# A change to a kernel

A Trainium2 kernel in Tile for eight cores. Each change is traced through the code before it is run; then its result is given, and at the end why.

## The inputs

From the reference program:

~~~python
D_MODEL = 1024
BATCH = 1
SEQ = 256
DEPTH = 2
GRID_W = 64
CTX_LEN = 256
RWKV_HEAD = 64
RWKV_WIDTH = D_MODEL
RWKV_HEADS = RWKV_WIDTH // RWKV_HEAD
LORA_W = 64
LORA_A = 64
LORA_G = 160
GN_EPS = RWKV_HEAD * 1e-5
CONV_CH = D_MODEL
CONV_K = 31
PEER_HEADS = 8
PEER_NKEYS = 128
PEER_EXPERTS = PEER_NKEYS * PEER_NKEYS
PEER_QDIM = 256
PEER_HALF = PEER_QDIM // 2
PEER_TOPK = 16
PEER_CHUNK = 256
N_BRANCH = 2
NORM_EPS = 1e-6
LN_EPS = 1e-5
P_RWKV = 3 * RWKV_WIDTH + 2 * LORA_W + 2 * LORA_A + LORA_G
P_CONV = 2 * CONV_CH
P_GATE = N_BRANCH * D_MODEL
P_IN = P_RWKV + P_CONV + P_GATE
RWKV_SPLITS = (RWKV_WIDTH, 2 * RWKV_WIDTH, 3 * RWKV_WIDTH,
               3 * RWKV_WIDTH + LORA_W, 3 * RWKV_WIDTH + 2 * LORA_W,
               3 * RWKV_WIDTH + 2 * LORA_W + LORA_A, 3 * RWKV_WIDTH + 2 * LORA_W + 2 * LORA_A)
kernel_name = 'hybrid_rwkv7_conformer_peer_flow_block'
~~~

The reference program's inputs, by name, type and shape, before any split over the cores:

~~~text
x: bfloat16 [1, 256, 1024]
c: bfloat16 [1, 1024]
ctx: bfloat16 [1, 256, 1024]
c_ctx: bfloat16 [1024]
ada_w: bfloat16 [2, 1024, 6144]
ada_b: bfloat16 [2, 6144]
norm1_g: bfloat16 [2, 1024]
norm2_g: bfloat16 [2, 1024]
w_in: bfloat16 [2, 1024, 7584]
shift_mu: bfloat16 [2, 2, 3488]
w0: bfloat16 [2, 2, 1024]
w2: bfloat16 [2, 2, 64, 1024]
a0: bfloat16 [2, 2, 1024]
a2: bfloat16 [2, 2, 64, 1024]
g2: bfloat16 [2, 160, 1024]
k_k: bfloat16 [2, 1024]
k_a: bfloat16 [2, 1024]
r_k: bfloat16 [2, 16, 64]
lnx_g: bfloat16 [2, 1024]
lnx_b: bfloat16 [2, 1024]
w_oA: bfloat16 [2, 1024, 1024]
conv_w: bfloat16 [2, 31, 1024]
cnorm_g: bfloat16 [2, 1024]
cnorm_b: bfloat16 [2, 1024]
w_oB: bfloat16 [2, 1024, 1024]
gate_b: bfloat16 [2, 2048]
w_out: bfloat16 [2, 1024, 1024]
w_q: bfloat16 [2, 1024, 2048]
sub_keys: bfloat16 [2, 8, 2, 128, 128]
peer_u: bfloat16 [2, 16384, 1024]
peer_v: bfloat16 [2, 16384, 1024]
final_g: bfloat16 [1024]
~~~

## The kernel

This version passes the check below. Parts that the changes do not touch are left out, as marked.

~~~python
import contextlib
import heapq
import numpy as np
import concourse.bass as bass
import concourse.tile as tile
from concourse import mybir
from concourse.kernels.custom_comms.mesh import (
    tile_mesh_allgather_device,
    tile_mesh_alltoall_device,
)
F = mybir.dt.float32
R = mybir.dt.float32r
B = mybir.dt.bfloat16
H = mybir.dt.float16
U32 = mybir.dt.uint32
AF = mybir.ActivationFunctionType
OP = mybir.AluOpType
AX = mybir.AxisListType
GROUPS = [list(range(8))]
CD2 = float(np.exp(-0.5)) / 2
ALL8 = ("core_a", "core_b", "hbm")
OSC = 1.0 / 16
def input_shard_spec():
    spec = {nm: (None, ALL8) for nm in ("norm1_g", "norm2_g", "cnorm_g", "cnorm_b", "k_k", "k_a", "lnx_g", "lnx_b")}
    spec.update({nm: (None, None, ALL8) for nm in ("x", "ctx", "w0", "a0", "g2", "w_oA", "conv_w", "w_oB", "w_out", "w_q")})
    spec.update(
        {
# ... lines 28 to 32 left out
            "peer_v": (None, ALL8, None),
            "final_g": (ALL8,),
        }
    )
    return spec
class Sched:
    def __init__(self):
        self.q, self.n, self.when, self.waiting = [], 0, {}, {}
    def start(self, gen, t=0.0, done=None):
        self.n += 1
        heapq.heappush(self.q, (t, self.n, gen, done))
    def fire(self, ev, t):
        self.when[ev] = t
        for tw, n, gen, done in self.waiting.pop(ev, []):
            heapq.heappush(self.q, (max(t, tw), n, gen, done))
    def run(self):
        while self.q:
            t, n, gen, done = heapq.heappop(self.q)
            while True:
                try:
                    r = next(gen)
                except StopIteration:
                    if done:
                        self.fire(done, t)
                    break
                if isinstance(r, tuple):
                    kind, arg = r[0], r[1]
                    if kind == "set":
                        self.fire(arg, t)
                    elif kind == "go":
                        self.start(r[2], t + (r[3] if len(r) > 3 else 0.0), arg)
                    elif arg in self.when:
                        t = max(t, self.when[arg])
                    else:
                        self.waiting.setdefault(arg, []).append((t, n, gen, done))
                        break
                    continue
                t += r
                heapq.heappush(self.q, (t, n, gen, done))
                break
        assert not self.waiting, list(self.waiting)
def kernel(tc, ins, outs):
    nc = tc.nc
    out = outs[0]
    V, S, G, T = nc.vector, nc.scalar, nc.gpsimd, nc.tensor
    pid = nc.sync.partition_id()
    st = {"cp": 0}
    def cp(o, i):
        st["cp"] += 1
        if st["cp"] % 3 == 0:
            V.tensor_copy(o, i)
        else:
            S.copy(o, i)
    p128 = np.arange(128)
    uu, tt = p128 // 64, p128 % 64
    same = (uu[:, None] == uu[None, :]).astype(np.float32)
    before = [(tt[:, None] < tt[None, :]) * same, (tt[:, None] > tt[None, :]) * same]
    incl_m = [(tt[:, None] <= tt[None, :]) * same, (tt[:, None] >= tt[None, :]) * same]
    hsel = np.stack([uu == 0, uu == 1], 1).astype(np.float32)
    parts = [
# ... lines 93 to 99 left out
        ("iota16", np.tile(np.arange(16)[None, :], (128, 1))),
        ("iota128", np.tile(p128[None, :], (128, 1))),
# ... lines 102 to 115 left out
    d_tab = nc.inline_tensor(tab, name="pid_table")
    def allgather(dst, src, stream=None):
        tile_mesh_allgather_device(tc, dst, src, "R p f -> S p R f", replica_groups=GROUPS, stream=stream)
    with contextlib.ExitStack() as es:
        cpool = es.enter_context(tc.sbuf_pool(name="const", bufs=1))
# ... lines 121 to 125 left out
        def ps(shape, dt=F):
            return pp.tile(shape, dt, name="ps", tag="ps")
        def A(shape, dt, name, tag=None, bufs=1):
            return ap.tile(shape, dt, name=name, tag=tag or name, bufs=bufs)
        def W(shape, dt, name, bufs=1, tag=None):
            return tp.tile(shape, dt, name=name, tag=tag or name, bufs=bufs)
        def CT(shape, dt, name):
            return cpool.tile(shape, dt, name=name)
        NCOL = cst.shape[1]
# ... lines 135 to 141 left out
        def put(i, name, src, n, eng):
            r0 = fill[i]
            eng.dma_start(out=pk[i][r0 : r0 + n, 0 : src.shape[-1]], in_=src)
            col[name] = (i, r0)
            fill[i] += n
# ... lines 147 to 150 left out
        def bulk(o, i, window=2, after=None):
            ins_ = nc.sync.dma_start(out=o, in_=i)
            if len(hist) >= window:
                tc.add_manual_dep(ins_.ins, hist[-window].ins.name, mybir.DependencyInfo(mybir.DependencyClass.Sync, mybir.DependencyReason.DATA), reason="bulk window")
            if after is not None:
                tc.add_manual_dep(ins_.ins, after.ins.name, mybir.DependencyInfo(mybir.DependencyClass.Sync, mybir.DependencyReason.DATA), reason="bulk start")
            hist.append(ins_)
# ... lines 158 to 161 left out
        for si, nm in enumerate(("ctx", "x")):
            xin = A([128, 2, 128], B, f"xin{si}", tag=f"ub{si}")
            nc.scalar.dma_start(out=xin[:], in_=ins[nm][0, :, :].rearrange("(q p) n -> p q n", p=128))
            xins.append(xin)
        adag = A([128, 4, 8, 128], B, "adag", tag="gsend")
        adat = [adag[:, i] for i in range(4)] + [A([128, 8, 128], B, f"ada{i}", tag=f"ge{i}")[:] for i in range(8)]
        ada = [adat[0:6], adat[6:12]]
        def load_ada(l, g):
            bulk(ada[l][g], ins["ada_w"][l, :, :].rearrange("(k p) n -> p k n", p=128)[:, :, bass.ds(pb + 1024 * g, 128)])
        sm = ins["shift_mu"][:, :, :].rearrange("l j p -> (l j) p")
        load_ada(0, 0)
        load_ada(0, 1)
        put(1, "ada_b", ins["ada_b"][:, :].rearrange("l (g n) -> (l g) n", n=1024)[:, own], 12, nc.sync)
        for nm in ("norm1_g", "norm2_g"):
            put(1, nm, ins[nm][:, :], 2, nc.gpsimd)
        for nm, o_ in (("mu_k", 1024), ("mu_v", 2048), ("mu_r", 0)):
            put(2, nm, sm[:, bass.ds(pb + o_, 128)], 4, nc.sync)
        put(3, "gate", ins["gate_b"][:, :].rearrange("l (g n) -> (l g) n", n=1024)[:, own], 4, nc.sync)
        put(2, "mu_w", sm[:, 3072:3200], 4, nc.gpsimd)
        put(2, "mu_a", sm[:, 3200:3328], 4, nc.gpsimd)
# ... lines 182 to 189 left out
        put(3, "r_k", ins["r_k"][:, :, :].rearrange("l h n -> l (h n)"), 2, nc.gpsimd)
        put(3, "final_g", ins["final_g"][:].rearrange("(o p) -> o p", o=1), 1, nc.gpsimd)
        put(3, "conv", ins["conv_w"][:, :, :].rearrange("l j p -> (l j) p"), 62, nc.gpsimd)
        cpt = CT([128, 64], F, "cpt")
        SH = CT([128, 2, 4, 128], R, "SH")
# ... lines 195 to 198 left out
        G.memset(Sz[:].bitcast(F), 0.0)
        ident_f = cv("ident")
        ident_b = CT([128, 128], B, "ident_b")
        V.tensor_copy(ident_b[:], ident_f)
        ident_r = CT([128, 128], R, "ident_r")
        V.tensor_copy(ident_r[:], ident_f)
        ident_h = CT([128, 128], H, "ident_h")
        V.tensor_copy(ident_h[:], ident_f)
        hsel_r = CT([128, 2], R, "hsel_r")
        V.tensor_copy(hsel_r[:], cv("hsel"))
        ones2_r = CT([128, 2], R, "ones2_r")
        V.tensor_copy(ones2_r[:], cv("ones2"))
        bm = [CT([128, 128], F, f"nb{d}") for d in range(2)]
        for d in range(2):
# ... lines 213 to 220 left out
        def unpack(i):
            pst = ps([128, 128], B)
            T.transpose(pst[:], pk[i][:], ident_b[:])
            pv[i] = CT([128, 128], F, f"pv{i}")
            V.tensor_copy(pv[i][:], pst[:])
        def C(name, k, n=1):
            i, r0 = col[name]
            return pv[i][:, r0 + k : r0 + k + n]
        xo = [A([128, 256], F, f"xo{s}") for s in range(2)]
        for s in range(2):
            pst = ps([128, 2, 128], B)
            for q in range(2):
                T.transpose(pst[:, q, :], xins[s][:, q, :], ident_b[:])
            V.tensor_copy(xo[s][:], pst[:].rearrange("p q t -> p (q t)"))
        unpack(0)
        sc_f = CT([128, 16], F, "sc_f")
        S.activation(sc_f[:], C("c", 0, 16), AF.Tanh, scale=0.5)
        V.scalar_tensor_tensor(out=sc_f[:], in0=sc_f[:], scalar=1.0, in1=C("c", 0, 16), op0=OP.add, op1=OP.mult)
        sc4 = CT([128, 8, 4], H, "sc4")
# ... lines 240 to 243 left out
        V.tensor_tensor(out=sc4[:, :, 2:4], in0=src, in1=hi_f[:], op=OP.subtract)
# ... lines 245 to 268 left out
        def derived():
            for j, nm in enumerate(("mu_r", "mu_k", "mu_v", "mu_w", "mu_a", "mu_g", "mu_h")):
                V.tensor_reduce(out=omu[:, :, j], in_=C(nm, 0, 4).rearrange("p (l j) -> p l j", j=2), axis=AX.X, op=OP.add)
            V.tensor_scalar(out=omu[:], in0=omu[:], scalar1=-1.0, scalar2=1.0, op0=OP.mult, op1=OP.add)
            V.tensor_scalar(out=kah[:, 0, :], in0=C("k_a", 0, 2), scalar1=0.5, scalar2=None, op0=OP.mult)
            V.tensor_scalar(out=kah[:, 1, :], in0=kah[:, 0, :], scalar1=-1.0, scalar2=1.0, op0=OP.mult, op1=OP.add)
            V.tensor_scalar(out=hb[:, 0:8], in0=C("w0", 0, 8), scalar1=0.5, scalar2=None, op0=OP.mult)
        def behind(name):
            return tc.issue_after(marks[name].ins) if name else contextlib.nullcontext()
        def last_trigger():
            return next(i_ for i_ in reversed(tc.nc.cur_bb.bb.instructions) if "Trigger" in type(i_).__name__)
        def rpow(dst, src_, mul, add, n, sfx):
            t_ = W([128, 8], F, "rp" + sfx)
            V.tensor_scalar(out=t_[:, 0:n], in0=src_, scalar1=mul, scalar2=add, op0=OP.mult, op1=OP.add)
            G.tensor_tensor(out=dst, in0=t_[:, 0:n], in1=mhalf[:, 0:n], op=OP.pow)
        def token_stats(srcs, s, nm):
            n = len(srcs)
            pq = ps([128, 2, n, 2])
            for j in range(2):
                for q, t_ in enumerate(srcs):
                    T.matmul(pq[:, j, q, :], t_[:, j * 128 : (j + 1) * 128], ones2_r[:], start=True, stop=True)
            mine = W([128, 2, n], F, f"{nm}m{s}")
            V.tensor_copy(mine[:], pq[:, :, :, 0])
            every = W([128, 8, 2 * n], F, f"{nm}e{s}")
            allgather(every[:], mine[:].rearrange("p j q -> p (j q)"), stream=f"{nm}{s}")
            yield 2.5
            tot = W([128, 2 * n], F, f"{nm}t{s}")
            V.tensor_reduce(out=tot[:], in_=every[:].rearrange("p r f -> p f r"), axis=AX.X, op=OP.add)
            return tot
        def spread(cols, n, nm):
            rb = W([128, n, 2, 128], R, nm, tag=f"k{n}", bufs=4 if n == 1 else 1)
            V.tensor_copy(rb[:], cols.unsqueeze(3).broadcast_to([128, n, 2, 128]))
            pr = ps([128, n, 256])
            for q in range(n):
                for j in range(2):
                    marks[nm] = T.matmul(pr[:, q, j * 128 : (j + 1) * 128], rb[:, q, j, :], ident_r[:], start=True, stop=True)
            return pr
        def norm_mod(l, wch, s):
            sq = W([128, 256], R, f"nsq{s}")
            S.activation(sq[:], xo[s][:], AF.Square)
            tot = yield from token_stats([sq], s, "n")
            rs = W([128, 1, 2], F, f"rs{s}")
            rpow(rs[:, 0, :], tot[:], 1.0 / 1024, 1e-6, 2, f"{s}")
            yield 1.3
            pr = spread(rs[:], 1, f"nrb{l}{wch}{s}")
            tm = W([128, 256], F, f"ntm{s}", tag=f"nsq{s}")
            V.tensor_tensor(out=tm[:], in0=xo[s][:], in1=pr[:, 0, :], op=OP.mult)
            hm = W([128, 256], H, f"nhm{s}")
            marks[f"hm{l}{wch}{s}"] = S.activation(hm[:], tm[:], AF.Identity, bias=mod[:, l, 3 * wch, s : s + 1], scale=modA[:, l, wch, s : s + 1])
            h = A([128, 8, 256], H, f"h{s}")
            allgather(h[:], hm[:], stream=f"h{s}")
            marks[f"n{l}{wch}{s}"] = last_trigger()
            yield ("set", f"n{l}{wch}{s}")
            yield 4.5
            return h
        NW = 1312
# ... lines 325 to 330 left out
        def load_win(l):
            wi = wp.tile([128, 8, NW], B, name="w_in", tag="w_in")
            wsrc = ins["w_in"][l, :, :].rearrange("(k p) n -> p k n", p=128)
            def piece(nm, sofs, n):
                o = wofs[nm]
                bulk(wi[:, :, o : o + n], wsrc[:, :, sofs : sofs + n] if nm == "lora" else wsrc[:, :, bass.ds(pb + sofs, n)], 1 if l else 2, (marks["hm101"] if "hm101" in marks else marks["q01"]) if l else None)
            return wi, [lambda a_=a_: piece(*a_) for a_ in offs]
        def load_lora(l):
            w = {}
            w["w2"] = wp.tile([128, 128], B, name="w2t", tag="w2t", bufs=2)
            nc.sync.dma_start(out=w["w2"][:], in_=ins["w2"][l, :, :, :].rearrange("d k n -> (d k) n"))
            w["a2"] = wp.tile([128, 128], B, name="a2t", tag="a2t", bufs=2)
            nc.sync.dma_start(out=w["a2"][:], in_=ins["a2"][l, :, :, :].rearrange("d k n -> (d k) n"))
            w["g2"] = wp.tile([128, 2, 128], B, name="g2t", tag="g2t", bufs=2)
            nc.sync.dma_start(out=w["g2"][:, 0, :], in_=ins["g2"][l, 0:128, :])
            nc.sync.dma_start(out=w["g2"][0:32, 1, :], in_=ins["g2"][l, 128:160, :])
            return w
        def load_o(l, w):
            for nm in ("w_oB", "w_oA", "w_out"):
                w[nm] = wp.tile([128, 8, 128], B, name=nm, tag=nm)
                bulk(w[nm][:], ins[nm][l, :, :].rearrange("(k p) n -> p k n", p=128))
        def load_q(l, w):
            w["q"] = wp.tile([128, 8, 256], B, name="w_q", tag="w_q")
            bulk(w["q"][:], ins["w_q"][l, :, :].rearrange("(k p) n -> p k n", p=128))
            skr = W([128, 2, 128], B, "skr")
            nc.sync.dma_start(out=skr[:], in_=ins["sub_keys"][l, 0, :, :, :].rearrange("c n d -> n c d"))
            w["sk"] = wp.tile([128, 2, 128], F, name="skT", tag="skT")
            pst = ps([128, 2, 128], B)
            for c in range(2):
                T.transpose(pst[:, c, :], skr[:, c, :], ident_b[:])
            V.tensor_copy(w["sk"][:], pst[:])
        SET1 = {"sig": "ge0", "at": "ge1", "IN": "ge2", "EX": "ge3", "HT": "ge4", "En": "ge5", "BKT": "ge6", "Uc": "ge7", "Xa": "u0", "WT": "u1", "MbT": "u2", "MkT": "u3"}
        def mix(l, s, w, emit, sinit, prevF, prevL):
            sfx = f"{s}"
            tagn = f"{l}{s}"
            wi = w["in"]
            tg = lambda nm: nm + "0" if s == 0 else SET1.get(nm, nm + "1")
            h = yield from norm_mod(l, 0, s)
            def proj(nm, n=128):
                pz = ps([128, 256])
                for k in range(8):
                    T.matmul(pz[0:n, :], wi[:, k, wofs[nm] : wofs[nm] + n], h[:, k, :], start=(k == 0), stop=(k == 7))
                return pz
            def shifted(nm, j, n=128):
                pz = proj(nm, n)
                z = A([128, 256], F, "z" + nm, tag={"g": "zw", "h": "za"}.get(nm, "z" + nm))
                S.activation(z[0:n, :], pz[0:n, :], AF.Copy, scale=omu[0:n, l, j : j + 1])
                mu = "mu_" + nm
                V.scalar_tensor_tensor(out=z[0:n, 1:256], in0=pz[0:n, 0:255], scalar=C(mu, 2 * l)[0:n], in1=z[0:n, 1:256], op0=OP.mult, op1=OP.add)
                V.scalar_tensor_tensor(out=z[0:n, 0:255], in0=pz[0:n, 1:256], scalar=C(mu, 2 * l + 1)[0:n], in1=z[0:n, 0:255], op0=OP.mult, op1=OP.add)
                return z
            if prevF:
                yield ("wait", prevF)
            if emit:
                gts = A([128, 2, 256], F, "gts" + sfx, tag="gq" + sfx)
                tB = A([128, 256], F, "tB" + sfx)
            else:
                gts = tB = None
            zk = shifted("k", 1)
# ... lines 390 to 398 left out
            sqk = W([128, 256], R, "sqk")
            S.activation(sqk[:], zk[:], AF.Square, scale=C("k_k", l))
            pq = ps([128, 2, 2])
            for j in range(2):
                T.matmul(pq[:, j, :], sqk[:, j * 128 : (j + 1) * 128], hsel_r[:], start=True, stop=True)
            t_ = W([128, 4], F, "kn")
            V.tensor_scalar(out=t_[:], in0=pq[:].rearrange("p j h -> p (j h)"), scalar1=1e-24, scalar2=None, op0=OP.max)
            ki = W([128, 4], F, "ki")
            G.tensor_tensor(out=ki[:], in0=t_[:], in1=mhalf[:, 0:4], op=OP.pow)
            if (l, s) == (1, 0):
                yield ("wait", "sum01")
                with tc.issue_after(marks["sum01"].ins):
                    zv = shifted("v", 2)
            else:
                zv = shifted("v", 2)
            vh = A([128, 256], H, "vh")
# ... lines 415 to 418 left out
            for d in range(2):
# ... lines 420 to 423 left out
                T.matmul(pa_[:], w["a2"][r_, :], ta[r_, :], start=True, stop=True)
                S.activation(sig[:, d, :], pw_[:], AF.Tanh, bias=hb[:, 2 * l + d : 2 * l + d + 1], scale=0.5)
                S.activation(at[:, d, :], pa_[:], AF.Tanh, bias=hb[:, 4 + 2 * l + d : 5 + 2 * l + d], scale=0.5)
            kb_ = W([128, 4, 64], R, "exb", tag="k1", bufs=4)
            V.tensor_copy(kb_[:], ki[:].unsqueeze(2).broadcast_to([128, 4, 64]))
# ... lines 429 to 433 left out
            yield 1.5
            S.activation(sig[:], sig[:], AF.Copy, bias=1.0)
            v4 = lambda t2: t2.rearrange("p (u t) -> p u t", t=64)
            b2 = lambda t2: t2.unsqueeze(1).broadcast_to([128, 2, 256])
            IN = A([128, 2, 256], F, "IN", tag=tg("IN"))
            EX = A([128, 2, 256], F, "EX", tag=tg("EX"))
            HT = A([128, 2, 256], F, "HT", tag=tg("HT"))
# ... lines 441 to 450 left out
            etot = A([128, 2, 4], F, "etot", bufs=2)
            S.activation(etot[:, 0, :].unsqueeze(2), tot0, AF.Exp, scale=-CD2)
            S.activation(etot[:, 1, :].unsqueeze(2), tot1, AF.Exp, scale=-CD2)
            yield 1.5
            Ee, Eh = EX, HT
            S.activation(Ee[:], EX[:], AF.Exp, scale=-CD2)
            En = A([128, 2, 256], F, "En", tag=tg("En"))
            S.activation(En[:], IN[:], AF.Exp, scale=CD2)
            S.activation(Eh[:], HT[:], AF.Exp, scale=-CD2)
            Ei = IN
            if emit:
                S.activation(Ei[:], IN[:], AF.Exp, scale=-CD2)
            kd = A([128, 2, 256], F, "kd")
            S.activation(kd[:], at[:], AF.Identity, scale=kah[:, 0, l : l + 1], bias=kah[:, 1, l : l + 1])
            V.tensor_tensor(out=kd[:], in0=kd[:], in1=b2(zk[:]), op=OP.mult)
            S.activation(at[:], at[:], AF.Copy, scale=0.5, bias=0.5)
            bt = A([128, 2, 256], F, "bt")
            V.tensor_tensor(out=bt[:], in0=at[:], in1=b2(kkt[:]), op=OP.mult)
# ... lines 469 to 489 left out
            def bonus():
# ... lines 491 to 494 left out
                sgh = W([128, 2, 256], H, "sgh")
                S.activation(sgh[:, 0, :], zg[:], AF.Tanh, scale=0.5)
                S.activation(sgh[0:32, 1, :], zh[0:32, :], AF.Tanh, scale=0.5)
                V.tensor_scalar(out=sgh[:, 0, :], in0=sgh[:, 0, :], scalar1=1.0, scalar2=None, op0=OP.add)
                V.tensor_scalar(out=sgh[0:32, 1, :], in0=sgh[0:32, 1, :], scalar1=1.0, scalar2=None, op0=OP.add)
# ... lines 500 to 503 left out
                gl = late["gl"] = A([128, 256], F, "gl", tag=tg("gl"))
                S.activation(gl[:], pg[:], AF.Copy, scale=0.5 * OSC)
                skd = W([128, 256], F, "skd", tag="one")
                V.tensor_tensor(out=skd[:], in0=kd[:, 0, :], in1=kd[:, 1, :], op=OP.add)
                sqb = W([128, 256], R, "sqb", tag="sqk")
                V.scalar_tensor_tensor(out=sqb[:], in0=zr[:], scalar=C("r_k", l), in1=skd[:], op0=OP.mult, op1=OP.mult)
                yield 2.0
                pq = ps([128, 2, 2])
                for j in range(2):
                    T.matmul(pq[:, j, :], sqb[:, j * 128 : (j + 1) * 128], hsel_r[:], start=True, stop=True)
                kb_ = W([128, 4, 64], R, "exb", tag="k1", bufs=4)
                V.tensor_copy(kb_[:], pq[:].rearrange("p j h -> p (j h)").unsqueeze(2).broadcast_to([128, 4, 64]))
                pn = ps([128, 256])
                for j in range(2):
# ... lines 518 to 521 left out
            X = A([128, 4, 4, 64], H, "Xa", tag=tg("Xa"))
            pt = ps([128, 4, 128])
            for dp in range(4):
                T.matmul(pt[:, dp, :], rk[dp // 2][:, dp % 2, 0, :], ident_r[:], start=True, stop=True)
            S.copy(X[:, :, 0:2, :].rearrange("p a h k -> p a (h k)"), pt[:])
            Vt = A([128, 2, 128], H, "Vt", tag=tg("Vt"))
            pt = ps([128, 2, 128])
            for p in range(2):
                T.matmul(pt[:, p, :], vh[:, p * 128 : (p + 1) * 128], ident_h[:], start=True, stop=True)
            S.copy(Vt[:], pt[:])
            NT = A([128, 8, 128], H, "NTa", tag=tg("sig"))
            N = A([128, 8, 128], H, "Na", tag=tg("at"))
# ... lines 534 to 538 left out
            for hd in range(2):
                r_ = slice(64 * hd, 64 * hd + 64)
                for d in range(2):
                    un = slice(4 * hd + 2 * d, 4 * hd + 2 * d + 2)
                    nn = 2 if emit else 1
                    p1 = ps([128, 2, 2, 128])
                    p2 = ps([128, 2, 2, 128])
# ... lines 546 to 559 left out
            BKT = A([128, 2, 4, 128], H, "BKT", tag=tg("BKT"))
            BhT, KhT = BKT[:, 0], BKT[:, 1]
            for srcB, dstB in ((bh, BhT), (kh, KhT)):
                pt = ps([128, 4, 128])
                for dp in range(4):
                    T.matmul(pt[:, dp, :], srcB[:, dp // 2, dp % 2, :], ident_h[:], start=True, stop=True)
                S.copy(dstB, pt[:])
            early = (l, s) == (1, 1)
            if emit:
# ... lines 569 to 577 left out
            for it in range(6):
                nx = "b" if it % 2 == 0 else "a"
                if it < 5:
                    NT2 = A([128, 8, 128], H, "NT" + nx, tag=tg("IN" if nx == "b" else "sig"))
                    if it < 4:
                        N2 = A([128, 8, 128], H, "N" + nx, tag=tg("EX" if nx == "b" else "at"))
                    for g4 in range(2):
                        us = slice(4 * g4, 4 * g4 + 4)
# ... lines 586 to 594 left out
                        yield 0.6
                X2 = A([128, 4, 4, 64], H, "X" + nx, tag=tg("En" if nx == "b" else "Xa"))
                for g2 in range(2):
                    pt = ps([128, 2, 4, 64])
# ... lines 599 to 607 left out
                X = X2
                if it < 5:
                    NT = NT2
                    if it < 4:
                        N = N2
            WT = A([128, 4, 128], R, "WT", tag=tg("WT"))
# ... lines 614 to 626 left out
            for stp in range(4):
                for d in range(2):
                    c = stp if d == 0 else 3 - stp
                    p, u2 = c // 2, c % 2
                    dp = 2 * d + p
                    r_ = slice(64 * u2, 64 * u2 + 64)
                    Sin = sinit[d] if stp == 0 else SH[:, d, stp, :]
                    entry[d][c] = Sin
                    p1 = ps([128, 128])
                    T.matmul(p1[:], WT[:, dp, :], Sin, start=True, stop=True)
                    V.scalar_tensor_tensor(out=Uc[r_, dp, :], in0=p1[r_, :], scalar=-1.0, in1=X[r_, dp, 2:4, :].rearrange("p h v -> p (h v)"), op0=OP.mult, op1=OP.subtract)
                    if stp < 3 or s == 0:
                        So = SH[:, d, stp + 1, :] if stp < 3 else Sfin[:, d, :]
                        p2 = ps([128, 128])
                        T.matmul(p2[:], KhT[r_, dp, :], Vt[r_, p, :], start=True, stop=False)
# ... lines 642 to 675 left out
            yield 2.5
            pq = ps([128, 2, 2, 2])
            for q in range(2):
                for j in range(2):
                    T.matmul(pq[:, q, j, :], o_t[:, q, j * 128 : (j + 1) * 128], hsel_r[:], start=True, stop=True)
            ms = W([128, 2, 4], F, "ms")
            V.tensor_scalar(out=ms[:], in0=pq[:].rearrange("p q j h -> p q (j h)"), scalar1=1.0 / 64, scalar2=None, op0=OP.mult)
            vr = W([128, 4], F, "vr")
            V.tensor_tensor(out=vr[:], in0=ms[:, 0, :], in1=ms[:, 0, :], op=OP.mult)
# ... lines 685 to 704 left out
            oall = A([128, 8, 256], H, "oall" + sfx, tag="exa" + sfx)
            allgather(oall[:], mo[:], stream="o" + sfx)
            yield ("set", "L" + tagn)
            yield 5.5
# ... lines 709 to 717 left out
            mall = A([128, 8, 256], H, "mall" + sfx, tag="exb" + sfx)
            allgather(mall[:], mm_[:], stream="o" + sfx)
            yield 5.5
            py = ps([128, 256])
            for k in range(8):
                marks["yo" + tagn] = T.matmul(py[:], w["w_out"][:, k, :], mall[:, k, :], start=(k == 0), stop=(k == 7))
            yield ("set", "yo" + tagn)
            V.scalar_tensor_tensor(out=xo[s][:], in0=py[:], scalar=mod[:, l, 2, s : s + 1], in1=xo[s][:], op0=OP.mult, op1=OP.add)
            yield 1.5
            yield ("set", "mix" + tagn)
        def conv(l, s, w, proj, gts, tB):
            sfx = f"{s}"
            pcg = proj("cg")
            sg_ = W([128, 256], F, "sg_" + sfx)
            S.activation(sg_[:], pcg[:], AF.Tanh, scale=0.5)
            yield 1.0
            pcu = proj("cu")
            ub = A([128, 640], H, "ub", tag=f"ub{s}")
            G.memset(ub[:], 0.0)
            if s == 0:
                c0, taps = 15, [(j, j) for j in range(31)]
            else:
                c0, taps = 192, [(j, 192 + 64 * (j - 15)) for j in range(12, 19)]
            V.scalar_tensor_tensor(out=ub[:, c0 : c0 + 256], in0=sg_[:], scalar=1.0, in1=pcu[:], op0=OP.add, op1=OP.mult)
            yield 1.0
            pconv = pacc.tile([128, 256], F, name="pconv", tag=f"acc{s}")
            for i, (j, o0) in enumerate(taps):
                dg = W([128, 128], B, "dg", bufs=4)
                if i % 3 < 2:
                    S.activation(dg[:], ident_b[:], AF.Copy, scale=cwh[:, 31 * l + j : 31 * l + j + 1])
                else:
                    G.tensor_scalar(out=dg[:], in0=ident_b[:], scalar1=cwh[:, 31 * l + j : 31 * l + j + 1], scalar2=None, op0=OP.mult)
                T.matmul(pconv[:], dg[:], ub[:, o0 : o0 + 256], start=(i == 0), stop=(i == len(taps) - 1))
                if i % 2:
                    yield 0.5
            cst_ = [W([128, 256], R, f"cst{q}{s}") for q in range(2)]
            S.copy(cst_[0][:], pconv[:])
            S.activation(cst_[1][:], pconv[:], AF.Square)
            yield 1.0
            for gi, nm in ((1, "gB"), (0, "gA")):
                pg = proj(nm)
                S.activation(gts[:, gi, :], pg[:], AF.Tanh, bias=hb[:, 8 + 2 * l + gi : 9 + 2 * l + gi], scale=0.5)
                if gi == 1:
                    tot = yield from token_stats(cst_, s, "cn")
            yield ("set", f"gates{l}{s}")
            ms = W([128, 4], F, "ms2" + sfx)
            V.tensor_scalar(out=ms[:], in0=tot[:], scalar1=1.0 / 1024, scalar2=None, op0=OP.mult)
            m3 = ms[:].rearrange("p (j q) -> p q j", q=2)
            vr = W([128, 2], F, "vr2" + sfx)
# ... lines 767 to 773 left out
            if (l, s) == (1, 1):
                yield ("wait", "O11")
            with behind("O11" if (l, s) == (1, 1) else None):
                pr = spread(rm[:], 2, "crb")
            tl = W([128, 256], F, "tl", tag="k1", bufs=4)
            V.tensor_tensor(out=tl[:], in0=cst_[0][:].bitcast(F), in1=pr[:, 0, :], op=OP.mult)
            V.tensor_tensor(out=tl[:], in0=tl[:], in1=pr[:, 1, :], op=OP.subtract)
            th = W([128, 256], F, "th", tag="sg_" + sfx)
            S.activation(th[:], tl[:], AF.Tanh, scale=cnh[:, l : l + 1], bias=cnh[:, 2 + l : 3 + l])
            xx = W([128, 256], F, "xx", tag="k1", bufs=4)
            S.activation(xx[:], tl[:], AF.Identity, scale=C("cnorm_g", l), bias=C("cnorm_b", l))
            cs = W([128, 256], H, "cs" + sfx)
            V.scalar_tensor_tensor(out=cs[:], in0=th[:], scalar=1.0, in1=xx[:], op0=OP.add, op1=OP.mult)
            call = A([128, 8, 256], H, "call", tag="exb" + sfx)
            allgather(call[:], cs[:], stream="c" + sfx)
            yield 5.5
            pyb = ps([128, 256])
# ... lines 791 to 795 left out
        GE = [[f"ge{4 * s_ + i}" for i in range(4)] for s_ in range(2)]
        UT = [nm + "0" for nm in ("sig", "at", "IN", "EX", "HT", "En", "Xa", "WT", "MbT", "MkT", "BKT")] + ["bE", "kE", "bt", "u0", "u1"]
        def turn(l):
            held[f"ut{l}"] = []
            for e in range(16):
# ... lines 801 to 806 left out
                yield 2.0
                pst = ps([128, 8, 128], B)
                for k in range(8):
                    T.transpose(pst[:, k, :], uin[:, k * 128 : (k + 1) * 128], ident_b[:])
                ut = A([128, 8, 128], B, "ut", tag=UT[e])
                (V.tensor_copy if e % 3 == 2 else S.copy)(ut[:], pst[:])
                held[f"ut{l}"].append(ut)
                yield ("set", f"ut{l}_{e}")
                yield 0.5
        HID_GATES = {(0, 0, 0): "gn01", (0, 0, 2): "ya01", (0, 0, 4): "yo01", (0, 1, 6): "rs01"}
        def hidden(l, s):
            h2 = held[f"h2{l}{s}"]
            ge = held[f"ge{l}{s}"] = [A([128, 4, 256], H, "ge", tag=GE[s][i]) for i in range(4)]
            for e2 in range(8):
                yield ("wait", f"ut{l}_{2 * e2 + 1}")
# ... lines 822 to 825 left out
                with behind(gate):
                    for i in range(2):
                        for k in range(8):
                            T.matmul(ph[:, i, :], held[f"ut{l}"][2 * e2 + i][:, k, :], h2[:, k, :], start=(k == 0), stop=(k == 7))
                S.copy(ge[e2 // 2][:, 2 * (e2 % 2) : 2 * (e2 % 2) + 2, :], ph[:])
                yield 2.0
            for q in range(4):
                S.activation(ge[q][:], ge[q][:], AF.Gelu)
        i16 = CT([128, 16, 16], B, "iota16_b")
        def peer(l, s, w, prev):
# ... lines 836 to 853 left out
            for t in range(2):
                scb = A([128, 2, 2, 128], F, "scb", tag=("exa", "exb")[t] + sfx)
                scs, sc2 = [], []
                for c in range(2):
# ... lines 858 to 860 left out
                    sc2.append(scb[:, 1, c, :])
                    S.copy(scs[c], psc[:])
                for op_ in range(5):
                    for c in range(2):
# ... lines 865 to 871 left out
                        elif op_ == 3:
                            V.max(hi, sc2[c])
                        else:
                            V.max_index(idxu[:, t, c, 8:16], hi, sc2[c])
                yield 2.6
# ... lines 877 to 882 left out
            for op_ in range(5):
                for t in range(2):
# ... lines 885 to 891 left out
                    elif op_ == 3:
                        V.max(hi, cand2[t][:])
                    else:
                        V.max_index(posu[:, t, 8:16], hi, cand2[t][:])
            yield 4.5
# ... lines 897 to 905 left out
            V.tensor_scalar(out=ij[:, :, 1], in0=posu[:], scalar1=15, scalar2=None, op0=OP.bitwise_and)
            ijf = W([128, 4, 16], B, "ijf")
            V.tensor_copy(ijf[:], ij[:].rearrange("p t c k -> p (t c) k"))
            idxf = W([128, 4, 16], B, "idxf")
            V.tensor_copy(idxf[:], idxu[:].rearrange("p t c k -> p (t c) k"))
            eq = W([128, 4, 16, 16], B, "eq", tag="k2")
            for f in range(4):
                V.tensor_tensor(out=eq[:, f], in0=ijf[:, f].unsqueeze(2).broadcast_to([128, 16, 16]), in1=i16[:], op=OP.is_equal)
            for f in range(4):
                V.tensor_tensor(out=eq[:, f], in0=eq[:, f], in1=idxf[:, f].unsqueeze(1).broadcast_to([128, 16, 16]), op=OP.mult)
            for wd in (8, 4, 2):
                V.tensor_tensor(out=eq[:, :, :, 0:wd], in0=eq[:, :, :, 0:wd], in1=eq[:, :, :, wd : 2 * wd], op=OP.add)
            V.tensor_tensor(out=rt[:, :, 0:2, :], in0=eq[:, :, :, 0].rearrange("p (t c) k -> p t c k", t=2), in1=eq[:, :, :, 1].rearrange("p (t c) k -> p t c k", t=2), op=OP.add)
            V.reciprocal(sm_[:], sm_[:])
            V.tensor_tensor(out=rt[:, :, 2, :], in0=ex[:], in1=sm_[:].unsqueeze(2).broadcast_to([128, 2, 16]), op=OP.mult)
            rta = A([128, 8, 96], B, "rta", tag="exb" + sfx)
            allgather(rta[:], rt[:].rearrange("p t q k -> p (t q k)"), stream="r" + sfx)
            yield ("set", "top" + tagn)
            yield 9.0
            rsel = A([128, 6, 8, 16], F, "rsel", tag="exa" + sfx)
            V.tensor_copy(rsel[:].rearrange("p f r k -> p r f k"), rta[:].rearrange("p r (f k) -> p r f k", k=16))
            pst = ps([128, 3, 32])
            for qn in range(3):
                for t in range(2):
                    marks["rs" + tagn] = T.matmul(pst[:, qn, :], rsel[:, 3 * t + qn, :, :].rearrange("p r k -> p (r k)"), cpt[:, 32 * t : 32 + 32 * t], start=(t == 0), stop=(t == 1))
            yield ("set", "rs" + tagn)
            kT = A([128, 3, 32], B, "kT" + sfx)
            V.tensor_copy(kT[:], pst[:])
            yield 1.5
            if prev:
                yield ("wait", "G" + prev)
            gs = A([128, 128, 32], B, "gs", tag="gsend")
            for b8 in range(8):
                tk = slice(4 * b8, 4 * b8 + 4)
                bc = lambda q: kT[:, q, tk].unsqueeze(1).broadcast_to([128, 128, 4])
                Ao = W([128, 128, 4], B, "Ao", bufs=2)
                V.tensor_tensor(out=Ao[:], in0=iota_rep[:], in1=bc(0), op=OP.is_equal)
                Bo = W([128, 128, 4], B, "Bo", bufs=2)
                V.tensor_tensor(out=Bo[:], in0=iota_rep[:], in1=bc(1), op=OP.is_equal)
                V.tensor_tensor(out=Bo[:], in0=Bo[:], in1=bc(2), op=OP.mult)
                pg = ps([128, 4, 128])
                for j in range(4):
                    T.matmul(pg[:, j, :], Bo[:, :, j], Ao[:, :, j], start=True, stop=True)
                S.copy(gs[:, :, 4 * b8 : 4 * b8 + 4].rearrange("p i t -> p t i"), pg[:])
                yield 1.2
            gsv = gs[:].rearrange("p (s i) t -> p s (i t)", s=8)
            gr = []
            for q, tg in enumerate(("exa", "exb")):
                gr.append(A([128, 8, 256], B, f"gr{q}{s}", tag=tg + sfx))
                tile_mesh_alltoall_device(tc, gr[q][:], gsv[:, :, 256 * q : 256 * q + 256], replica_groups=GROUPS, stream=f"g{q}{s}")
            yield ("set", "G" + tagn)
            yield 4.0
            yield ("wait", "hid" + tagn)
            ge = [held[f"ge{tagn}"][e // 4][:, e % 4, :] for e in range(16)]
            for e in range(16):
                g4 = ge[e].rearrange("p (r t) -> p r t", r=8)
                V.tensor_tensor(out=g4, in0=g4, in1=gr[e // 8][:].rearrange("p r (i t) -> p r i t", i=8)[:, :, e % 8, :], op=OP.mult)
                if e % 4 == 3:
                    yield 0.9
            if prev:
                yield ("wait", "V" + prev)
            part = A([128, 8, 256], B, "part", tag="exb" + sfx)
            for hf in range(2):
                acc = [pacc.tile([128, 2, 256], F, name=f"acc{i}", tag=f"acc{i}") for i in range(2)]
                gate = {("01", 1): "nrb100", ("00", 0): "rs01"}.get((tagn, hf))
                if gate:
                    yield ("wait", {"nrb100": "n100"}.get(gate, gate))
                for e in range(16):
                    if e % 2 == 0:
                        vw = A([128, 2, 512], B, "vw", tag=("u2", "u3", "vw", "u0", "u1", "MbT0", "MkT0")[(e // 2 + 8 * hf) % 7])
                        bulk(vw[:], ins["peer_v"][l, e * 128 : (e + 2) * 128, hf * 512 : (hf + 1) * 512].rearrange("(a p) n -> p a n", p=128), 5)
                    with behind(gate if e == 0 else None):
                        for i in range(4):
                            T.matmul(acc[i // 2][:, i % 2, :], vw[:, e % 2, i * 128 : (i + 1) * 128], ge[e], start=(e == 0 and i % 2 == 0), stop=(e == 15), skip_group_check=True)
                    yield 0.55
                for i in range(2):
                    with tc.issue_after(marks["hm100"].ins) if hf and tagn == "01" else contextlib.nullcontext():
                        S.copy(part[:, 4 * hf + 2 * i : 4 * hf + 2 * i + 2, :], acc[i][:])
            yield ("set", "V" + tagn)
            recv = A([128, 8, 256], B, "recv", tag="exa" + sfx)
            if tagn == "01":
                yield ("wait", "n100")
            with tc.issue_after(marks["n100"]) if tagn == "01" else contextlib.nullcontext():
                tile_mesh_alltoall_device(tc, recv[:], part[:], replica_groups=GROUPS, stream="g0" + sfx)
            yield 5.0
            py = ps([128, 256])
            for r_ in range(8):
                marks["sum" + tagn] = T.matmul(py[:], ident_b[:], recv[:, r_, :], start=(r_ == 0), stop=(r_ == 7))
            yield ("set", "sum" + tagn)
            V.scalar_tensor_tensor(out=xo[s][:], in0=py[:], scalar=mod[:, l, 5, s : s + 1], in1=xo[s][:], op0=OP.mult, op1=OP.add)
            yield 1.5
        zero = [Sz[:], Sz[:]]
        fin = [Sfin[:, 0, :], Sfin[:, 1, :]]
        sch = Sched()
        ws = [{}, {}]
        unpack(1)
        unpack(2)
        modulation(0, 0, 2)
        derived()
        ws[0]["in"], pieces = load_win(0)
        for p_ in pieces:
            p_()
        ws[0].update(load_lora(0))
        for g in range(2, 6):
            load_ada(0, g)
        nc.sync.dma_start(out=cpt[:], in_=d_tab[bass.ds(pid, 1), :, :].rearrange("o p f -> (o p) f"))
        load_o(0, ws[0])
        for g in range(6):
            load_ada(1, g)
        def stream(s):
            yield from mix(0, s, ws[0], True, fin if s else zero, "bon00" if s else None, "L00" if s else None)
            yield from peer(0, s, ws[0], "00" if s else None)
            yield ("wait", "win1")
            if s == 0:
                yield ("wait", "hid01")
            yield from mix(1, s, ws[1], s == 1, fin if s else zero, "M10" if s else "bon01", "L10" if s else "L01")
            if s == 0:
                return
            yield from peer(1, s, ws[1], None)
            yield ("set", "end")
        def rest():
            yield ("wait", "M00")
            guard = contextlib.ExitStack()
            for i_ in marks["M00"]:
                guard.enter_context(tc.issue_after(i_))
            with guard:
                late_setup()
            yield 2.0
            load_q(0, ws[0])
        def late_setup():
            unpack(3)
            V.tensor_scalar(out=hb[:, 8:12], in0=C("gate", 0, 4), scalar1=0.5, scalar2=None, op0=OP.mult)
            V.tensor_scalar(out=cnh[:], in0=C("cnorm_g", 0, 4), scalar1=0.5, scalar2=None, op0=OP.mult)
            V.tensor_scalar(out=cwh[:], in0=C("conv", 0, 62), scalar1=0.5, scalar2=None, op0=OP.mult)
            V.tensor_copy(i16[:], cv("iota16").unsqueeze(1).broadcast_to([128, 16, 16]))
            V.tensor_copy(iota_rep[:], cv("iota128").unsqueeze(2).broadcast_to([128, 128, 4]))
            modulation(0, 2, 6)
            modulation(1, 0, 6)
        def loads():
            yield ("wait", "gates01")
            yield ("wait", "h201")
            ws[1]["in"], pieces = load_win(1)
            for p_ in pieces[0:3]:
                p_()
                yield 2.0
            ws[1].update(load_lora(1))
            yield ("set", "win1")
            yield ("wait", "n101")
            for p_ in pieces[3:]:
                p_()
            load_o(1, ws[1])
            load_q(1, ws[1])
        def turns():
            yield ("wait", "O00")
            yield ("go", "turn0", turn(0))
            yield ("wait", "turn0")
            yield ("wait", "hid01")
            yield ("wait", "L10")
            yield ("go", "turn1", turn(1))
        sch.start(turns(), 0.0)
        sch.start(stream(0), 0.0)
        sch.start(stream(1), 4.0)
        sch.start(rest(), 0.0)
        sch.start(loads(), 0.0)
        sch.run()
        sq = W([128, 256], R, "nsq1")
        S.activation(sq[:], xo[1][:], AF.Square)
        fx = W([128, 256], F, "fx", tag="nsq0")
        V.tensor_scalar(out=fx[:], in0=xo[1][:], scalar1=C("final_g", 0), scalar2=None, op0=OP.mult)
        gen = token_stats([sq], 1, "n")
        try:
            while True:
                next(gen)
        except StopIteration as e_:
            tot = e_.value
        rs = W([128, 2], F, "rs1")
        rpow(rs[:], tot[:], 1.0 / 1024, 1e-6, 2, "1")
        pst = ps([128, 2, 128])
        for q in range(2):
            T.transpose(pst[:, q, :], fx[:, q * 128 : (q + 1) * 128], ident_f)
        fo = W([128, 2, 128], B, "nhm1")
        S.activation(fo[:, 0, :], pst[:, 0, :], AF.Copy, scale=rs[:, 0:1])
        V.tensor_scalar(out=fo[:, 1, :], in0=pst[:, 1, :], scalar1=rs[:, 1:2], scalar2=None, op0=OP.mult)
        fall = A([128, 8, 2, 128], B, "fall", tag="h1")
        allgather(fall[:].rearrange("p r q c -> p r (q c)"), fo[:].rearrange("p q c -> p (q c)"), stream="h1")
        for q in range(2):
            (nc.sync if q else nc.scalar).dma_start(out=out[0, q * 128 : (q + 1) * 128, :].rearrange("p (r c) -> p r c", c=128), in_=fall[:, :, q, :])
~~~

## The check

Each version is built for the chip and then run in the instruction-level simulator with its race detector on. The run must end, and the outputs must be finite and agree with the reference within bounds. A version can fail by a data race, a semaphore race, a deadlock, NaN or inf, wrong values, a read of memory that it has not written, or a refusal by the build. The simulator fills memory that was never written with NaN and refuses most reads of bytes that still belong to an earlier tile. Tile gives a tile its slot at its first write; tiles of one tag take their slots in the order in which the code first writes them, while other ready work may be reordered; a deadlock over slots is found when the kernel is built.

## Change 1, to the kernel above

~~~diff
--- before.py
+++ after.py
@@ -1068,25 +1068,29 @@
         sch.start(rest(), 0.0)
         sch.start(loads(), 0.0)
         sch.run()
+        fx = W([128, 256], F, "fx", tag="nsq0")
+        V.tensor_scalar(out=fx[:], in0=xo[1][:], scalar1=C("final_g", 0), scalar2=None, op0=OP.mult)
         sq = W([128, 256], R, "nsq1")
         S.activation(sq[:], xo[1][:], AF.Square)
-        fx = W([128, 256], F, "fx", tag="nsq0")
-        V.tensor_scalar(out=fx[:], in0=xo[1][:], scalar1=C("final_g", 0), scalar2=None, op0=OP.mult)
-        gen = token_stats([sq], 1, "n")
-        try:
-            while True:
-                next(gen)
-        except StopIteration as e_:
-            tot = e_.value
+        pst = ps([128, 2, 128])
+        pq = ps([128, 2, 2])
+        for q in range(2):
+            T.transpose(pst[:, q, :], fx[:, q * 128 : (q + 1) * 128], ident_f)
+            T.matmul(pq[:, q, :], sq[:, q * 128 : (q + 1) * 128], ones2_r[:], start=True, stop=True)
+        fo = W([128, 2, 65], F, "fo", tag="cst01")
+        S.copy(fo[:, 0, 0:64].bitcast(B), pst[:, 0, :])
+        V.tensor_copy(fo[:, 1, 0:64].bitcast(B), pst[:, 1, :])
+        V.tensor_copy(fo[:, :, 64:65], pq[:, :, 0:1])
+        fall = A([128, 8, 2, 65], F, "fall", tag="gsend")
+        allgather(fall[:].rearrange("p r q c -> p r (q c)"), fo[:].rearrange("p q c -> p (q c)"), stream="h1")
+        tot = W([128, 2], F, "nt1")
+        V.tensor_reduce(out=tot[:], in_=fall[:, :, :, 64].rearrange("p r q -> p q r"), axis=AX.X, op=OP.add)
         rs = W([128, 2], F, "rs1")
         rpow(rs[:], tot[:], 1.0 / 1024, 1e-6, 2, "1")
-        pst = ps([128, 2, 128])
         for q in range(2):
-            T.transpose(pst[:, q, :], fx[:, q * 128 : (q + 1) * 128], ident_f)
-        fo = W([128, 2, 128], B, "nhm1")
-        S.activation(fo[:, 0, :], pst[:, 0, :], AF.Copy, scale=rs[:, 0:1])
-        V.tensor_scalar(out=fo[:, 1, :], in0=pst[:, 1, :], scalar1=rs[:, 1:2], scalar2=None, op0=OP.mult)
-        fall = A([128, 8, 2, 128], B, "fall", tag="h1")
-        allgather(fall[:].rearrange("p r q c -> p r (q c)"), fo[:].rearrange("p q c -> p (q c)"), stream="h1")
-        for q in range(2):
-            (nc.sync if q else nc.scalar).dma_start(out=out[0, q * 128 : (q + 1) * 128, :].rearrange("p (r c) -> p r c", c=128), in_=fall[:, :, q, :])
+            fin_ = A([128, 8, 128], B, "fin", tag=f"ge{q}")
+            if q:
+                V.tensor_scalar(out=fin_[:], in0=fall[:].bitcast(B)[:, :, q, 0:128], scalar1=rs[:, q : q + 1], scalar2=None, op0=OP.mult)
+            else:
+                S.activation(fin_[:], fall[:].bitcast(B)[:, :, q, 0:128], AF.Copy, scale=rs[:, q : q + 1])
+            (nc.sync if q else nc.scalar).dma_start(out=out[0, q * 128 : (q + 1) * 128, :], in_=fin_[:].rearrange("p r c -> p (r c)"))
~~~

### Trace

1. The diff has one hunk, the tail after `sch.run()`.
 - `fx` (tag `nsq0`) now precedes `sq` (tag `nsq1`).
 - `token_stats` and its gather on stream `n1` go. In their place stand `pst`, `pq` (PSUM tag `ps`), and matmuls of `sq` with `ones2_r` into `pq[:, q, :]`.
 - `fo` becomes [128,2,65] F under tag `cst01`. It carries 128 bf16 values in 64 words, plus one sum.
 - `fall` becomes [128,8,2,65] F under tag `gsend`, gathered on stream `h1`.
 - `tot` (`nt1`) is reduced from `fall[:, :, :, 64]`.
 - `fin_` (tags `ge0`, `ge1`) is scaled from `fall[:].bitcast(B)[:, :, q, 0:128]` and stored by two DMAs.

2. Algebra. Before, x·g was transposed, then scaled by rs, cast to bf16 and gathered. Now x·g is cast to bf16, gathered, then scaled and cast again. The result has two bf16 roundings instead of one, about 2^-9 relative each. The output was bf16 already, so this roughly doubles a rounding error of 0.2 percent and closes for ordinary bounds.

3. Is the rs index right? In `token_stats`, `mine[:, j, q]` comes from `t_[:, j*128:(j+1)*128]` as the stationary operand, so output partition p holds token j*128+p, summed over this core's 128 channels. The new `pq[:, q, :]` uses `sq[:, q*128:(q+1)*128]` in the same way. `pst[:, q, :]` is the transpose of fx columns q*128 onward, so partition p is again token q*128+p. Thus `rs[:, q:q+1]` scales the matching rows.

4. Shapes of the tail. `fo` has 2*65 = 130 words per partition. `fall` rearranged "p r q c -> p r (q c)" is [128,8,130], and the source is [128,130]. `allgather` uses "R p f -> S p R f", and both sides are F. At rank r, word q*65+64 is that rank's sum. The reduction input `fall[:, :, :, 64]` is [128,8,2], rearranged to [128,2,8]. Axis X reduces over ranks and gives [128,2], matching `tot[:]`.

5. Bitcast of a slice: `fo[:, 0, 0:64].bitcast(B)`. The slice has shape [128,64] with unit last step, giving [128,128] bf16. Its row begins at word 0, or word 65 for q=1, byte 260, a multiple of four and hence of two. The destination widths equal `pst[:, q, :]`, 128. `fall[:].bitcast(B)` makes the last dimension 130 and the whole [128,8,2,130]; `[:, :, q, 0:128]` is [128,8,128]. The first 128 bf16 are the data and the last two are the sum's bits, which are excluded. Last-rank check, r=7, q=1: bf16 offset (7*2+1)*130 = 1950, end 2078, within 2080. The alignment is legal. The kernel elsewhere bitcasts only equal-size types in printed lines (`Sz[:].bitcast(F)`). Does a size-changing bitcast scale the last dimension? No printed line states it. A contiguous last dimension leaves only the usual meaning, so a small risk remains.

6. Does writing bf16 bits through an F tile lose dependencies? Both views name the tile `fo`, and Tile tracks accesses by tile. The writes to words 0-63 and 64 together cover all 65 words of both q, so the gather reads no unwritten byte. A bf16 pair viewed as fp32 may look like NaN in the gather source: two bf16 packed into a word have the high half's exponent, and a finite bf16 has exponent below 255, so the fp32 word is finite also. The gather is a same-dtype move F to F, with no cast.

7. Who writes what each instruction reads? `fx` reads `xo[1]` and `C("final_g", 0)` on `pv[3]`, as before. `sq` is R, written by `S.activation`. `ones2_r` is R, a constant. `T.transpose` of F `fx` with `ident_f` writes F `pst`, the former pairing. All are present at this point.

8. PSUM. `pst` is [128,2,128] F, 1024 bytes; `pq` is [128,2,2] F, 16 bytes. Each tile is padded to a bank. Both have tag `ps`, with the buffer count unprinted; are two concurrently live tiles available? The `mix` code holds `p1` and `p2` of `ps` in one loop, so at least two slots likely serve. First-write order: `pst` by the transpose at q=0, then `pq` by the matmul at q=0, the order of allocation. Both releases follow from the S and V copies, which wait on nothing later. No slot cycle.

9. Does interleaving transposes and matmuls upset accumulation? The two tiles sit in different banks. Every `pq` matmul has start=True, clearing the bank's bits and overwriting its own columns; the q=1 start leaves q=0 data intact, since the Trainium skill says bits rather than data are cleared. Nothing accumulates.

10. Does a bank conflict occur between S and V reading `pst`? `S.copy` reads `pst[:, 0, :]` while `V.tensor_copy` reads `pst[:, 1, :]`, the same bank and partitions. The Trainium skill says ScalarE-read with VectorE-read on one bank × quadrant collides, and also that Tile's bank tracker serializes any same-bank pair of two engines within a tensor. So the two are ordered. The old tail likewise had S and V reading the two halves of one `pst`.

11. Tags and slots. `cst01` is the tag of `cst_` with q=0, s=1 (`f"cst{q}{s}"`): [128,256] R, 1024 bytes. `fo` is 2*65*4 = 520 bytes, fits. Its last reader, conv(1,1), is `cst_[0]` in `tl`, finished before the tail in code order. `gsend` held `adag` and `gs`: gs is 128*32*2 = 8192 bytes; `fall` is 8*2*65*4 = 4160, fits. `gs` of peer(1,1) was last read by alltoall, which precedes the end. `ge0`/`ge1` hold 1024 elements × 2 = 2048 bytes; `fin_` is 8*128*2 = 2048. The last tenants of ge0, ge1 are either `ge` of s=0 (layer 0) or SET1 temporaries `sig`, `at` in mix(1,1); both are finished with. Every tag is in the matching pool: `cst01` and `nt1` in W, `gsend` and `ge` in A. `nt1` was [128, 2n] F of `token_stats` named `nt1`, so shape [128,2] is the same. No space growth.

12. First-write order on shared tags: `fx` takes `nsq0` and `sq` takes `nsq1`; each tag has one new tile, so their exchange cannot invert an order. The prior tenant `ntm1` of `nsq1` was consumed long before.

13. Stream `h1` earlier carried [128,256] H, 512 bytes per partition; now 130 F, 520 bytes. Does the collective keep per-stream scratch sized by its first use? Its body is not printed. Stream `o1` carries equal sizes, but `n1` carried only n=1 payloads, and `g0`+sfx is used for one shape. However the old tail passed B [128,256], of another dtype than H, on `h1`, so the dtype is not fixed to the stream; the byte size was the same, 512. Here 520 exceeds it by 8. Streams `r1`, `c1` also have fixed sizes. So no printed line exercises a change in size on one stream. This is an unseen line and cannot be made a finding.

14. Ordering of the gather against the other cores: `fall` in `gsend` receives remote writes. Another core could write into this core's slot while its previous tenant `gs` is still read by its own alltoall sends. If the device gather writes directly into peer SBUF, the readiness signals guard; the language of Tile says a collective's ready signals are waited for by peers. The old receiver `h1` held a gathered tile as well, so receivers in reused slots are ordinary (`rta`, `gr`, `recv`). `gsend` is new as a receiver but is subject to the same tile tracking, as the destination is passed to the builder.

15. Engine legality. `V.tensor_scalar` reads bf16 SBUF [128,8,128] with an F pointer scalar; `S.activation` Copy with `scale=rs` pointer was used before. `G.tensor_tensor` pow in `rpow` uses `t_[:, 0:2]` of tag `rp1`, unchanged. `tot` is F, so no low-precision accumulation check arises. Output DMA: rows of `out[0, q*128...]` are [128,1024], source [128,1024] bf16, equal dtypes, on sync and scalar queues. The channel order is rank-major, r*128+c, as before.

16. Weighed: every byte read is written, tags fit, indices match, and PSUM pairs are ordered by Tile. The riskiest new access is the bf16 view of `fall`, closed by `fall[:].bitcast(B)[:, :, q, 0:128]` stopping before the sum's two halves at 128 and 129. What remains open is the unprinted handling of stream `h1` with a 520-byte payload. The forecast is a pass.

Verdict before the run: it passes the check (chance of passing: 77 in 100).

### Result

The version passed the check.

## Why change 1 passed

A near version produced NaN or inf:

~~~text
concourse.bass_interp.WorkerFailure: Worker process crashed during simulation: 1 (exit code 1), 3 (exit code 1), 4 (exit code 1), 5 (exit code 1), 6 (exit code 1), 7 (exit code 1), 8 (exit code 1)
Worker 1 raised bass_rust.NonfiniteError: fo_5923 has 1 nan elements, 0.0030048076923076925%
(The other workers' errors are in this exception's `raised`, and on stderr.)
~~~

From that version to this one:

~~~diff
--- before.py
+++ after.py
@@ -1078,12 +1078,12 @@
             T.transpose(pst[:, q, :], fx[:, q * 128 : (q + 1) * 128], ident_f)
             T.matmul(pq[:, q, :], sq[:, q * 128 : (q + 1) * 128], ones2_r[:], start=True, stop=True)
-        fo = W([128, 2, 130], B, "fo", tag="cst01")
-        S.copy(fo[:, 0, 0:128], pst[:, 0, :])
-        V.tensor_copy(fo[:, 1, 0:128], pst[:, 1, :])
-        V.tensor_copy(fo[:, :, 128:130].bitcast(F), pq[:, :, 0:1])
-        fall = A([128, 8, 2, 130], B, "fall", tag="gsend")
+        fo = W([128, 2, 65], F, "fo", tag="cst01")
+        S.copy(fo[:, 0, 0:64].bitcast(B), pst[:, 0, :])
+        V.tensor_copy(fo[:, 1, 0:64].bitcast(B), pst[:, 1, :])
+        V.tensor_copy(fo[:, :, 64:65], pq[:, :, 0:1])
+        fall = A([128, 8, 2, 65], F, "fall", tag="gsend")
         allgather(fall[:].rearrange("p r q c -> p r (q c)"), fo[:].rearrange("p q c -> p (q c)"), stream="h1")
         tot = W([128, 2], F, "nt1")
-        V.tensor_reduce(out=tot[:], in_=fall[:, :, :, 128:130].bitcast(F).rearrange("p r q o -> p (q o) r"), axis=AX.X, op=OP.add)
+        V.tensor_reduce(out=tot[:], in_=fall[:, :, :, 64].rearrange("p r q -> p q r"), axis=AX.X, op=OP.add)
         rs = W([128, 2], F, "rs1")
         rpow(rs[:], tot[:], 1.0 / 1024, 1e-6, 2, "1")
@@ -1091,6 +1091,6 @@
             fin_ = A([128, 8, 128], B, "fin", tag=f"ge{q}")
             if q:
-                V.tensor_scalar(out=fin_[:], in0=fall[:, :, q, 0:128], scalar1=rs[:, q : q + 1], scalar2=None, op0=OP.mult)
+                V.tensor_scalar(out=fin_[:], in0=fall[:].bitcast(B)[:, :, q, 0:128], scalar1=rs[:, q : q + 1], scalar2=None, op0=OP.mult)
             else:
-                S.activation(fin_[:], fall[:, :, q, 0:128], AF.Copy, scale=rs[:, q : q + 1])
+                S.activation(fin_[:], fall[:].bitcast(B)[:, :, q, 0:128], AF.Copy, scale=rs[:, q : q + 1])
             (nc.sync if q else nc.scalar).dma_start(out=out[0, q * 128 : (q + 1) * 128, :], in_=fin_[:].rearrange("p r c -> p (r c)"))
~~~

The riskiest place is the packing of a float32 sum beside bf16 data in one gathered tile. `fo = W([128, 2, 65], F, "fo", tag="cst01")` keeps it right. The sum sits in word 64 as a whole float32. Words 0 to 63 each hold two bf16 values; the upper one supplies the word's sign and exponent, so two finite bf16 values always make a finite float32.

The near version declared `fo` as B, [128, 2, 130], and put the sum in through `fo[:, :, 128:130].bitcast(F)`. The bf16 view then exposed the sum's low 16 mantissa bits as a number of their own. The message fits: 1 NaN among 128 × 2 × 130 = 33280 elements is 0.0030048 percent. With random low bits, 254 of 65536 patterns are NaN, so 256 sums give about one per core.

The percentage shows that all 33280 bf16 elements of `fo` were judged, the sum's halves among them. Whether the tile's declared type or the type of the reading view decides, the message does not tell, since both were B. The message names `fo`, not the instruction; the gather's send is the likely reader. On the receiving side, `fall[:].bitcast(B)[:, :, q, 0:128]` leaves out halves 128 and 129, and `fall[:, :, :, 64]` reads the sum as F.

On a chip. No chip run of this version is shown, and a pass in the simulator leaves that open.

The trace in hindsight. Step 6 decided it: bf16 pairs read as float32 words stay finite, and the gather moves F to F. One detail in step 11 is wrong, without effect on the forecast: the last tenants of `ge0` and `ge1` in the printed code are not `sig` and `at` but the matrices `NTa` and `Na` of mix(1,1), which take the same tags through `tg("sig")` and `tg("at")`; they too are finished before the tail. Step 16 ranks the view of `fall` as the riskiest access and names the excluded halves; the near version broke one stage earlier, at `fo`, which step 6 had covered.

The pass settles for the simulator step 5's doubt about a size-changing `bitcast` and step 13's about 520 bytes per partition on stream `h1` after 512. Step 13 rested on the unprinted body of the collective, step 8 on an unprinted buffer count, and step 11 partly on left-out lines of `mix` and `conv`.

To carry over. When a change packs values of two widths into one tile that is sent whole, check under which type every reader sees each word: a float32 split into bf16 halves can show a NaN, while finite bf16 pairs seen as float32 cannot.
